# A change to a kernel

A Trainium2 kernel in raw Bass. Each change is traced through the code before it is run; then its result is given, and at the end why.

## The inputs

From the reference program:

~~~python
D_MODEL = 1024
BATCH = 1
SEQ = 256
DEPTH = 2
CHUNK = 64
Q_BLOCK = 128
HEAD_DIM = 64
SB_HEADS = 4
MLA_HEADS = 8
MLA_Q_RANK = 256
MLA_KV_RANK = 128
MLA_NOPE = 64
MLA_ROPE = 32
MLA_V = 64
ROPE_THETA = 10000.0
CK_HEADS = 4
CK_LEFT_CHUNKS = 8
REL_CLIP = 128
D_SB = SB_HEADS * HEAD_DIM
D_MLA = MLA_HEADS * MLA_V
D_CK = CK_HEADS * HEAD_DIM
D_MIX = D_SB + D_MLA + D_CK
IN_SIZES = (D_SB, D_SB, D_SB, MLA_Q_RANK, MLA_KV_RANK, MLA_ROPE, D_CK, D_CK, D_CK)
IN_COLS = sum(IN_SIZES)
IN_SPLITS = tuple(int(v) for v in np.cumsum(IN_SIZES)[:-1])
GROUP_SPLITS = (D_SB, D_SB + D_MLA)
D_FF = 2816
N_EXPERTS = 8
TOP_K = 2
N_DENSE = (DEPTH + 1) // 2
N_MOE = DEPTH // 2
EPS = 1e-6
NEG = -1e30
DEPTH_2 = 1
SSD_EXPAND = 2
D_INNER = SSD_EXPAND * D_MODEL
SSD_HEAD_DIM = 64
SSD_HEADS = D_INNER // SSD_HEAD_DIM
SSD_GROUPS = 8
D_STATE = 128
SSD_CONV = 4
SSD_CHUNK = 128
SSD_CONV_DIM = D_INNER + 2 * SSD_GROUPS * D_STATE
SSD_NORM_GROUP = D_INNER // SSD_GROUPS
ATTN_BLOCK = 128
def setup_inputs(seed=0):
    out = dict(first_inputs(seed))
    for name, value in second_inputs(seed + 1).items():
        if name != "x":
            out[name + "_2"] = value
    return out
def setup_inputs(seed=0):
    import zlib
    import numpy as np
    out = dict(_drawn_inputs(seed))
    spreads = {}
    factors = {'mla_q_norm': 2.801,
     'mla_q_qknorm': 3.122,
     'ck_q_qknorm': 3.772,
     'ck_k_qknorm': 3.929,
     'ssd_conv_b_2': 4.431,
     'q_norm_g_2': 8.0,
     'k_norm_g_2': 8.0,
     'ffn_conv_b_2': 4.606}
    for name, (base, spread) in spreads.items():
        noise = np.random.default_rng([zlib.crc32(name.encode()), seed]).standard_normal(out[name].shape)
        drawn = base * np.exp(spread * noise) if base else spread * noise
        out[name] = __import__('jax').numpy.asarray(drawn.astype(out[name].dtype))
    for name, factor in factors.items():
        out[name] = (out[name] * factor).astype(out[name].dtype)
    return out
~~~

## The kernel

This version passes the check below. Parts that the changes do not touch are left out, as marked.

~~~python
from contextlib import ExitStack, contextmanager
import numpy as np
import concourse.bass as bass
from concourse import mybir
F32 = mybir.dt.float32
FR = mybir.dt.float32r
I32 = mybir.dt.int32
ALU = mybir.AluOpType
ACT = mybir.ActivationFunctionType
AX = mybir.AxisListType
T, D, FF, NE = 256, 1024, 2816, 8
KT = D // 128
# ... lines 13 to 15 left out
RING = 4
NS = 4
HALF = 1024
EPS = 1e-6
# ... lines 20 to 27 left out
    for n0 in range(c0, c1, 512):
# ... lines 29 to 37 left out
        (key, name, idx, [(k, n0, 512) for k in range(FT - 4, FT)]) for n0 in (0, 512)]
def gate_up(key, gate, up, idx):
    out = []
    for n0 in range(0, FF, 512):
        n1 = min(FF, n0 + 512)
# ... lines 43 to 54 left out
        mod = ada(0, 2048, 6144) if l == 0 else []
# ... lines 56 to 89 left out
    for _, _, _, blocks in p:
# ... lines 91 to 93 left out
COLS = {}
# ... lines 95 to 131 left out
class Signal:
    def __init__(self, sem, again):
        self.sem, self.n, self.at, self.named, self.again = sem, 0, {}, set(), again
    def up(self, key=None, by=1):
# ... lines 136 to 138 left out
        return by
    def here(self, key):
        if self.again():
            return
        assert key not in self.named, key
        self.named.add(key)
        self.at[key] = self.n
class Unit:
    def __init__(self, K, e, done, own):
        self.K, self.e, self.done, self.own, self.held, self.q = K, e, done, own, {}, 0
    def wait_ge(self, signal, *keys):
        for key in keys:
            value = key if isinstance(key, int) else signal.at[key] if self.K.counted else 0
            if value > self.held.get(id(signal), 0):
                self.held[id(signal)] = value
                if self.e is not None:
                    self.e.wait_ge(signal.sem, value)
class Tensor(Unit):
    def __init__(self, K, e):
        super().__init__(K, e, K.pe, [K.pe])
        self.free = [[] for _ in range(8)]
    def take(self, b):
        for signal, key in self.free[b]:
            self.wait_ge(signal, key)
    def given(self, b, *when):
        self.free[b] = when
    def mm(self, out, lhsT, rhs, start, stop, done=None):
        inc = done is not None and self.done.up(done if done is not True else None)
        if self.e is not None:
            i = self.e.matmul(out, lhsT, rhs, start=start, stop=stop, skip_group_check=True)
            if inc:
                i.then_inc(self.done.sem, inc)
    def mm3(self, out, l, r, start, stop, done=None):
        self.mm(out, l[0], r[0], start, False)
        self.mm(out, l[0], r[1], False, False)
        self.mm(out, l[1], r[0], False, stop, done)
    def tr(self, out, in_, done=None):
# ... lines 176 to 181 left out
    def chunk(self):
        q = self.q
        self.q += 1
        if q in self.K.sum_before:
            pe_accsum(self.K, self, self.K.sum_before[q])
        self.wait_ge(self.K.lo, q + 1)
        blocks = self.K.chunks[q][1]
        cols = blocks[0][2] * len(blocks)
        return q, self.K.whi[:, q % NS, 0:cols], self.K.wlo[:, q % NS, 0:cols], blocks
class Vector(Unit):
    def __init__(self, K, e):
        super().__init__(K, e, K.dve, [K.dve, K.lo])
    def last(self):
        self.wait_ge(self.done, self.done.n)
    def ts(self, out, in0, s1, s2, op0, op1=None, key=None, own=True):
        if own:
            self.last()
        inc = self.done.up(key)
        if self.e is not None:
            i = self.e.tensor_scalar(out, in0, s1, None, op0) if op1 is None else self.e.tensor_scalar(out, in0, s1, s2, op0, op1)
            i.then_inc(self.done.sem, inc)
    def tt(self, out, a, b, op, key=None, own=True):
        if own:
            self.last()
        inc = self.done.up(key)
        if self.e is not None:
            self.e.tensor_tensor(out, a, b, op).then_inc(self.done.sem, inc)
    def stt(self, out, a, s, b, op0, op1, key=None, own=True):
        if own:
            self.last()
        inc = self.done.up(key)
        if self.e is not None:
            self.e.scalar_tensor_tensor(out=out, in0=a, scalar=s, in1=b, op0=op0, op1=op1).then_inc(self.done.sem, inc)
    def red(self, out, a, op, key=None, own=True, negate=False):
# ... lines 216 to 220 left out
    def copy(self, out, a, key=None, own=True):
# ... lines 222 to 226 left out
    def recip(self, out, a, key=None, own=True):
# ... lines 228 to 232 left out
    def scan(self, out, a, key=None, own=True):
# ... lines 234 to 238 left out
    def split_to(self, n):
        K = self.K
        while self.q < n:
            q = self.q
            self.q += 1
            m, blocks, at = K.chunks[q]
            for a in K.acc_before.get(q, ()):
                accumulate(K, self, a)
            if q in K.keep_before:
                dve_keep(K, self, K.keep_before[q])
            cols = blocks[0][2] * len(blocks)
            self.wait_ge(K.hi, q + 1)
            inc = K.lo.up()
            if self.e is not None:
                src, hi = K.ring[:, m % RING, at:at + cols], K.whi[:, q % NS, 0:cols]
                i = self.e.tensor_tensor(K.wlo[:, q % NS, 0:cols], src, hi.bitcast(F32), ALU.subtract)
                i.then_inc(K.lo.sem, inc)
    def rstd(self, y, ssq, n, dim, key=None, own=True):
        K = self.K
# ... lines 258 to 265 left out
class Scalar(Unit):
    def __init__(self, K, e):
        super().__init__(K, e, K.act, [K.act, K.hi])
    def last(self):
        self.wait_ge(self.done, self.done.n)
    def act(self, out, a, fn, key=None, own=True, scale=1.0, bias=0.0, accum=None):
        if own:
            self.last()
        inc = self.done.up(key)
        if self.e is not None:
            if fn == ACT.Copy:
                i = self.e.activation(out, a, fn, scale=scale)
            elif accum is None:
                i = self.e.activation(out, a, fn, scale=scale, bias=bias)
            else:
                i = self.e.activation(out, a, fn, scale=scale, bias=bias, accum_out=accum)
            i.then_inc(self.done.sem, inc)
    def split_to(self, n):
        K = self.K
        while self.q < n:
            q = self.q
            self.q += 1
            m, blocks, at = K.chunks[q]
            cols = blocks[0][2] * len(blocks)
            self.wait_ge(K.full[m % RING], 16 * (m // RING + 1))
            if q >= NS:
                self.wait_ge(K.pe, ("w", q - NS))
            inc = K.hi.up()
            if self.e is not None:
                i = self.e.activation(K.whi[:, q % NS, 0:cols], K.ring[:, m % RING, at:at + cols], ACT.Copy)
                i.then_inc(K.hi.sem, inc)
class Sync(Unit):
# ... lines 298 to 300 left out
    def load_to(self, n):
        K = self.K
        while self.m < n:
# ... lines 304 to 309 left out
            if self.e is not None:
# ... lines 311 to 313 left out
                src = K.wstream[off * 128:(off + cols) * 128].rearrange("(p c) -> p c", p=128)
                self.e.dma_start(K.ring[:, m % RING, 0:cols], src).then_inc(full.sem, inc)
def when_over(K, x, body, first=None, then=None):
    q = x.q
    def start(way):
        x.q, x.held = q, dict(held)
        if first is not None:
            first()
    def end(way):
        if then is not None:
            then(way)
    had = [s.n for s in x.own]
    held = dict(x.held)
    if x.e is None:
        start(True)
        body()
        end(True)
    else:
        v = x.e.value_load(K.count[0:1, 8:9], min_val=0, max_val=256)
        with x.e.If(v > 128):
            start(True)
# ... lines 335 to 340 stand in the diff
            for s, n in zip(x.own, had):
                s.n = n
            after = x.q
            start(False)
            assert head == [s.n for s in x.own]
            for s, n, m in zip(x.own, head, tail):
                if m > n:
# ... lines 348 to 353 stand in the diff
def groups(K, key, kt):
    out, parts, k = [], [], 0
# ... lines 356 to 363 left out
def accumulate(K, v, m):
# ... lines 365 to 368 left out
    for n, (k, _, _) in enumerate(blocks):
        w, c = K.ring[:, m % RING, 1024 * n:1024 * n + 1024], K.cact[:, k:k + 1]
        key = ("acc", m) if n == len(blocks) - 1 else None
        if k == 0:
            v.wait_ge(K.pe, ("accsum", g - 2) if g >= 2 else ("nf0", "t", 6))
# ... lines 374 to 383 left out
def dve_keep(K, v, g):
    v.wait_ge(K.pe, ("accsum", g))
    v.tt(K.mod[:, 1, 8 * g:8 * g + 8], K.ps[7][:, 0:8], K.col("ab1", 8 * g, 8), ALU.add, key=("keep", g))
def act_start(K, a):
    a.wait_ge(K.s_in, 80)
    a.act(K.cact[:, :], K.col("c", 0, 8), ACT.Silu, key="cact")
    a.act(K.rout[:, 0, :], K.col("router", 0, 64), ACT.Copy, key="rout_hi")
# ... lines 391 to 402 stand in the diff
    v.copy(K.posf[:, :], K.posi[:, :])
    for i in range(2):
        v.ts(ang[:, i, :], K.cst("invf"), K.posf[:, i:i + 1], None, ALU.mult)
    for t, (shift, quarter) in enumerate(((0.0, 0.0), (0.25, float(np.float32(np.pi / 2))))):
        v.ts(n[:, :, :], ang[:, :, :], float(np.float32(1 / (2 * np.pi))), shift, ALU.mult, ALU.add)
        v.ts(n[:, :, :], n[:, :, :], MAGIC, None, ALU.add)
        v.ts(n[:, :, :], n[:, :, :], MAGIC, None, ALU.subtract)
        if t:
            v.wait_ge(K.act, ("turn", 0))
        v.stt(r[:, :, :], n[:, :, :], -TWO_PI_1, ang[:, :, :], ALU.mult, ALU.add)
        v.stt(r[:, :, :], n[:, :, :], -TWO_PI_2, r[:, :, :], ALU.mult, ALU.add)
# ... lines 414 to 419 stand in the diff
        a.wait_ge(K.dve, after(i))
        a.act(K.xn[:, i, c0:c1], K.x[:, i, c0:c1], ACT.Square, scale=1.0 / 32, accum=K.ssq[:, 2 * p + i:2 * p + i + 1],
# ... lines 422 to 440 stand in the diff
    v.recip(rs, K.sd[:, 0:2])
# ... lines 442 to 464 stand in the diff
        pe.wait_ge(K.dve, (s, "lo", k))
    return block
def pe_turn(K, pe, s, src, nblk, last, by=None, banks=(4, 5, 6, 7), np_=128, first=0):
    for b0 in range(first, nblk, 2):
        b = banks[(b0 // 2) % len(banks)]
        pe.take(b)
        js = range(b0, min(nblk, b0 + 2))
        for h, j in enumerate(js):
            for i in range(2):
                o = 256 * h + 128 * i
                pe.tr(K.ps[b][0:np_, o:o + 128], src(j, i), done=(s, "t", b0) if j == js[-1] and i else None)
        pe.given(b, (by or K.dve, (s, last, js[-1])))
def turned(K, j, banks=(4, 5, 6, 7), np_=128):
    b = banks[(j // 2) % len(banks)]
    return K.ps[b][0:np_, 256 * (j % 2):256 * (j % 2) + 256]
def act_gained(K, a, s, hi, nblk, gain, banks=(4, 5, 6, 7)):
    for j in range(nblk):
        a.wait_ge(K.pe, (s, "t", j // 2 * 2))
        a.act(hi[:, j, :], turned(K, j, banks), ACT.Identity, scale=gain(j), key=(s, "hi", j), own=False)
def dve_gained(K, v, s, hi, lo, nblk, gain, banks=(4, 5, 6, 7)):
    for j in range(nblk):
        v.wait_ge(K.act, (s, "hi", min(j | 1, nblk - 1)))
        v.stt(lo[:, j, :], turned(K, j, banks), gain(j), hi[:, j, :].bitcast(F32), ALU.mult, ALU.subtract,
              key=(s, "lo", j), own=False)
def act_split_t(K, a, s, hi, nblk):
    for j in range(nblk):
        a.wait_ge(K.pe, (s, "t", j // 2 * 2))
        a.act(hi[:, j, :], turned(K, j), ACT.Copy, key=(s, "hi", j), own=False)
def dve_split_t(K, v, s, hi, lo, nblk):
# ... lines 494 to 517 stand in the diff
def pe_rows(K, pe, key, lhs, kt, banks=(0, 1, 2, 3), by=(("dve", 0), ("dve", 1)), block=None):
    at = 0
    for n0, n, parts in groups(K, key, kt):
# ... lines 521 to 525 left out
        for q in parts:
            q, hi, lo, blocks = pe.chunk()
# ... lines 528 to 535 left out
        for b, (who, i) in zip(use, by):
            pe.given(b, (K.act if who == "act" else K.dve, (key, n0, i)))
def row_groups(K, x, key, kt, banks=(0, 1, 2, 3)):
    at = 0
# ... lines 540 to 546 stand in the diff
    for n0, n, use in row_groups(K, a, key, kt):
        a.act(dst[:, 0, n0:n0 + n], K.ps[use[0]][:, 0:n], ACT.Copy, key=(key, n0, 0), own=False)
def dve_rows(K, v, key, dst, kt):
    for n0, n, use in row_groups(K, v, key, kt):
        v.copy(dst[:, 1, n0:n0 + n], K.ps[use[1]][:, 0:n], key=(key, n0, 1), own=False)
# ... lines 552 to 557 stand in the diff
            if gate:
                v.tt(K.rtmp[:, 0:n], K.ps[b][:, 0:n], K.gate[:, n0:n0 + n], ALU.mult, key=(key, n0, i))
                v.tt(xs, xs, K.rtmp[:, 0:n], ALU.add, key=mark)
            else:
                v.tt(xs, K.ps[b][:, 0:n], xs, ALU.add, key=(key, n0, i))
                if mark:
# ... lines 564 to 574 stand in the diff
    pe.wait_ge(K.act, "cact")
    for u in range(u0, u1):
        pe.take(7)
# ... lines 578 to 595 left out
def dve_mods(K, v, u0, u1):
    for u in range(u0, u1):
        v.wait_ge(K.pe, ("mod", 2 * u + 1))
# ... lines 599 to 609 left out
    for half in range(2):
# ... lines 611 to 621 left out
    for half in range(2):
# ... lines 623 to 629 left out
MERGED = ((0, 256), (256, 768), (768, 1024))
# ... lines 631 to 634 left out
    last = {}
# ... lines 636 to 642 left out
def mixer_jobs(K):
    sb = jobs(4, kind="sb", which=None, c0=0, q=heads64(K.sbq), k=heads64(K.sbk),
              v=lambda h, kb: K.proj[:, kb, SBV + 64 * h:SBV + 64 * h + 64])
    ck = jobs(4, kind="ck", which=0, c0=768, q=heads64(K.ckq), k=heads64(K.ckk), scale=0.125,
              bias=lambda h0, n, S: K.bias[:, h0:h0 + n, 256 - S:256],
# ... lines 648 to 690 left out
    for g, dst, src in turned_weights(K, x, job):
# ... lines 692 to 697 left out
    for g, dst, src in turned_weights(K, x, job):
# ... lines 699 to 706 left out
    for g, _, _ in turned_weights(K, x, job):
# ... lines 708 to 715 left out
    i, h0, n, which = job["i"], job["h0"], job["n"], job["which"]
    src = K.ps[6][:, 0:n * 64].rearrange("p (h d) -> p h d", h=n)
# ... lines 718 to 721 left out
        v.copy(d, src, key=(s, x, "o"), own=False)
# ... lines 723 to 726 left out
        v.copy(d, src, key=(s, x, "o"), own=False)
    else:
        v.tt(d, src, rden.unsqueeze(2).to_broadcast([128, n, 64]), ALU.mult, key=(s, x, "o"))
def dve_softmax(K, v, s, x, job):
    i, h0, n, S, which = job["i"], job["h0"], job["n"], job["S"], job["which"]
    p = weights_of(K, job, x % 2)
    if job["before"] is not None:
        v.wait_ge(K.pe, (s, job["before"], "turned"))
    for j in range(2):
        v.wait_ge(K.pe, (s, x, "s", j))
        src = K.ps[2 * (x % 2) + j][:, 0:n // 2 * S].rearrange("p (h s) -> p h s", h=n // 2)
# ... lines 738 to 740 left out
    i, h0, n, which = job["i"], job["h0"], job["n"], job["which"]
# ... lines 742 to 751 left out
    z, _, _ = stick(K, job)
    for j in range(2):
        a.wait_ge(K.pe, (s, x, "s", j))
        src = K.ps[2 * (x % 2) + j][:, 0:n // 2 * S].rearrange("p (h s) -> p h s", h=n // 2)
# ... lines 756 to 759 left out
        z, t, _ = stick(K, js[x])
        a.act(t, z, ACT.Abs, key=(s, x, "abs"), own=False)
    for x in SB:
        z, t, _ = stick(K, js[x])
        a.wait_ge(K.act, (s, x, "abs"))
        a.act(t, t, ACT.Exp, scale=-1.0, key=(s, x, "small"), own=False)
    for x in SB:
        z, t, _ = stick(K, js[x])
        a.wait_ge(K.act, (s, x, "small"))
        a.act(t, t, ACT.Ln, bias=1.0, key=(s, x, "ln"), own=False)
def act_stick(K, a, s, x, job):
    z, _, _ = stick(K, job)
    a.wait_ge(K.dve, (s, x, "log"))
    a.act(z, z, ACT.Exp, key=(s, x, "p"))
# ... lines 774 to 785 left out
    v.tt(z, z, mneg, ALU.add, key=(s, x, "log"))
def pe_attention(K, pe, s, x, js, between=None):
# ... lines 788 to 795 left out
def act_attention(K, a, s, x, js, between=None):
# ... lines 797 to 802 left out
def dve_attention(K, v, s, x, js, between=None):
# ... lines 804 to 811 left out
def act_head_norms(K, a, s, vs, n, d):
    for u, w in enumerate(vs):
        sq = (K.sbuf2, K.sbuf3)[u % 2][:, 0:n * d].rearrange("p (h d) -> p h d", h=n)
        a.wait_ge(K.dve, (s, "ss", u - 2) if u >= 2 else (s, "free"))
        a.act(sq, w, ACT.Square, key=(s, "sq", u), own=False)
def dve_head_norms(K, v, s, vs, n, d):
    K.dve.here((s, "free"))
    for u in range(len(vs)):
        sq = (K.sbuf2, K.sbuf3)[u % 2][:, 0:n * d].rearrange("p (h d) -> p h d", h=n)
        v.wait_ge(K.act, (s, "sq", u))
# ... lines 822 to 837 left out
        v.tt(b, x2, sin, ALU.mult, own=False)
        v.tt(c, x2, cos, ALU.mult, own=False)
        v.tt(d, x1, sin, ALU.mult, own=False)
        v.tt(x1, a, b, ALU.subtract)
        v.tt(x2, c, d, ALU.add, own=False, key=s if h0 + m == n else None)
# ... lines 843 to 845 left out
    def here(place):
        if l == 0:
            mods(at[0], at[0] + SPREAD[place])
            at[0] += SPREAD[place]
    return here
def pe_mixer(K, pe, l):
# ... lines 852 to 857 left out
    def turn(x):
        pe_turn_weights(K, pe, s, x, js[x])
# ... lines 860 to 863 left out
    pe.wait_ge(K.dve, (s, "low", "rows"))
# ... lines 865 to 912 left out
def act_turned(K, a, s, dst, nblk, np_=128, gain=None, banks=(4, 5, 6, 7)):
# ... lines 914 to 919 left out
def dve_turned(K, v, s, dst, nblk, gain, np_=128, banks=(4, 5, 6, 7)):
# ... lines 921 to 923 left out
def act_mixer(K, a, l):
# ... lines 925 to 928 left out
    def turn(x):
        act_turn_weights(K, a, s, x, js[x])
    if a.e is not None:
        a.e.dma_start(K.bias, K.bias_d[:, l, :, :]).then_inc(K.s_bias.sem, 16)
# ... lines 933 to 982 left out
        c0, c1 = MERGED[n]
# ... lines 984 to 993 left out
    def turn(x):
        dve_turn_weights(K, v, s, x, js[x])
# ... lines 996 to 1052 left out
        for n, (c0, c1) in enumerate(MERGED):
# ... lines 1054 to 1060 left out
def pe_gate_up(K, pe, s, key, lhs, tiles, at_part=None, block=None):
    for c, (n0, n, _) in enumerate(groups(K, key + "g", KT)):
        for which in range(2):
# ... lines 1064 to 1067 left out
            while k < KT:
                if at_part is not None:
                    at_part(pe.q - K.parts[key + "g"][0])
                q, hi, lo, blocks = pe.chunk()
# ... lines 1072 to 1085 left out
    K.bank[name] = 4 + K.turns % 2
# ... lines 1087 to 1097 left out
def hidden(K, s, hf, c, n, i):
    src = K.ps[K.bank.get((s, "ht", c, i), 4)][:, 0:n].rearrange("p (q t) -> p q t", t=128)
    return src, *(h[:, 4 * c:4 * c + n // 128, 128 * i:128 * i + 128] for h in hf)
def act_turn_hidden(K, a, s, hf, c, n, tiles, before):
    for i in range(tiles):
        src, hi, _ = hidden(K, s, hf, c, n, i)
# ... lines 1104 to 1106 left out
        a.act(hi, src, ACT.Copy, key=(s, "hhi", c, i), own=False)
def dve_turn_hidden(K, v, s, hf, c, n, tiles):
    for i in range(tiles):
        src, hi, lo = hidden(K, s, hf, c, n, i)
        v.wait_ge(K.act, (s, "hhi", c, i))
        v.tt(lo, src, hi.bitcast(F32), ALU.subtract, key=(s, "hlo", c, i), own=False)
def act_gate_up(K, a, s, key, tiles, hf, before=None, at_part=None):
    for c, (n0, n, parts) in enumerate(groups(K, key + "g", KT)):
# ... lines 1115 to 1125 left out
        last = groups(K, key + "u", KT)[c][2][-1]
        a.split_to(min(last + 1 + NS, K.fence(last)))
def dve_gate_up(K, v, s, key, tiles, hf, at_part=None):
    for c, (n0, n, parts) in enumerate(groups(K, key + "g", KT)):
        if c == 0 and at_part is not None:
            at_part()
        v.split_to(min(parts[-1] + 1 + NS, K.fence(parts[-1])))
# ... lines 1133 to 1139 stand in the diff
            v.wait_ge(K.pe, ("w", last))
            if c >= 2:
                v.wait_ge(K.pe, (s, "ht", c - 2, i))
            v.tt(K.hrow[tiles][:, c % 2, i, 0:n], K.ps[b][:, 0:n], K.sil[tiles][:, c % 2, i, 0:n], ALU.mult, key=(s, "h", c, i), own=False)
def pe_down(K, pe, s, key, lhs, tiles, banks, turned_by, at_part=None):
    for b in banks:
        pe.take(b)
    for d, q in enumerate(K.parts[key]):
        if at_part is not None:
            at_part(d)
        pe.wait_ge(K.dve, turned_by(max(k for k, _, _ in K.chunks[q][1])))
        q, hi, lo, blocks = pe.chunk()
        last = d == len(K.parts[key]) - 1
# ... lines 1153 to 1155 left out
        for j, i in order:
            k, n0, _ = blocks[j]
# ... lines 1158 to 1163 left out
        for half in range(2):
# ... lines 1165 to 1177 left out
    parts = K.parts["ffnd"]
# ... lines 1179 to 1181 left out
def dve_dense(K, v):
    def spread():
        v.split_to(K.parts["ffng"][0] + 3 + NS - 1)
        dve_broadcast(K, v, "g2", K.mod[:, 0, 40:48])
    dve_gate_up(K, v, "ff", "ffn", 2, K.hf, at_part=spread)
    parts = K.parts["ffnd"]
    v.split_to(parts[4] + NS - 1)
    dve_turn_hidden(K, v, "ff", K.hf, 5, 256, 2)
    v.wait_ge(K.act, ("g2", "gate", 0), ("g2", "gate", 1))
# ... lines 1191 to 1198 stand in the diff
            if gate:
                v.tt(K.rtmp[:, 0:512], K.ps[2 * i + half][:, :], K.gate[:, 512 * half:512 * half + 512], ALU.mult, key=(s, "y", i, half))
# ... lines 1201 to 1213 stand in the diff
    for k in range(KT):
        block(k)
        o = slice(8 * k, 8 * k + 8)
        pe.mm3(K.ps[0][0:8, 0:256], (K.rout[:, 0, o], K.rout[:, 1, o]), (K.hT[:, k, :], K.hTl[:, k, :]), k == 0, k == KT - 1,
               done="logits" if k == KT - 1 else None)
    pe.given(0, (K.dve, "logits"))
# ... lines 1220 to 1238 left out
    a.act(ex, ex, ACT.Exp, key="ex")
# ... lines 1240 to 1261 left out
    v.tt(ex, m2, m1, ALU.subtract, key="ex")
# ... lines 1263 to 1269 left out
    v.tt(gat, gat, t, ALU.add, key="gates")
# ... lines 1271 to 1274 left out
def dve_place(K, v, s, e, tile, u, free, pg_free):
    rank, sel, gat = K.route("rank"), K.route("sel"), K.route("gat")
    if free is not None:
        v.wait_ge(K.pe, free)
# ... lines 1279 to 1296 left out
def act_high(K, a, s, u, half, low, free):
# ... lines 1298 to 1300 left out
    if low is not None:
        a.wait_ge(K.dve, low)
# ... lines 1303 to 1306 left out
    if free is not None:
        a.wait_ge(K.pe, free)
# ... lines 1309 to 1319 left out
def act_keep(K, a, s, u, free):
    a.wait_ge(K.pe, (s, "PG"))
    if free is not None:
        a.wait_ge(K.pe, free)
    a.act(K.PT[:, u, :], K.ps[K.bank.get((s, "PG"), 4)][:, 0:256], ACT.Copy, key=(s, "PT"))
def pe_product(K, pe, s, u, n):
    i, half = n // 2, n % 2
# ... lines 1327 to 1332 left out
    i, half = n // 2, n % 2
# ... lines 1334 to 1336 left out
def dve_finish(K, v, s, u, parts, free, halves=(0, 1)):
    if free is not None:
        v.wait_ge(K.pe, free)
    for half in halves:
# ... lines 1341 to 1343 left out
def moe_marks(e, over=False):
# ... lines 1345 to 1359 left out
def pe_expert(K, pe, e, over=False):
    s, u, before, last = moe_marks(e, over)
    key = f"moe{e}" + "x" * over
# ... lines 1363 to 1385 left out
def act_expert(K, a, e, over=False):
    s, u, before, last = moe_marks(e, over)
    key = f"moe{e}" + "x" * over
# ... lines 1389 to 1392 left out
    act_gate_up(K, a, s, key, 1, K.hf1, before=last and (last, "down"), at_part=spread)
    parts = K.parts[key + "d"]
# ... lines 1395 to 1404 left out
def dve_expert(K, v, e, over=False):
    s, u, before, last = moe_marks(e, over)
    key = f"moe{e}" + "x" * over
    def at_up():
        first = K.parts[key + "g"][0]
# ... lines 1410 to 1418 left out
    dve_gate_up(K, v, s, key, 1, K.hf1, at_part=None if over else at_up)
    parts = K.parts[key + "d"]
# ... lines 1421 to 1433 left out
def pe_moe(K, pe):
    pe_routing(K, pe)
    pe.wait_ge(K.dve, ("nf1", "xn0"))
    pe.wait_ge(K.act, ("nf1", "xn1"))
# ... lines 1438 to 1442 left out
    K.pe.here(("e", 7, "products"))
    pe.wait_ge(K.dve, "most")
    def over(e):
        s, u, before, last = moe_marks(e, True)
        pe_gather(K, pe, s, 0)
# ... lines 1448 to 1454 stand in the diff
    for e in range(NE):
        act_expert(K, a, e)
    a.wait_ge(K.dve, "most")
    def over(e):
        s, u, before, last = moe_marks(e, True)
        act_gather(K, a, s, 0, before, last)
# ... lines 1461 to 1470 stand in the diff
    dve_gather(K, v, ("e", 0), 0, 0, 0, None, None)
    for e in range(NE):
# ... lines 1473 to 1475 left out
        s, parts = ("e", 7), K.parts["moe7d"]
        for half in range(2):
# ... lines 1478 to 1482 left out
    def over(e):
        s, u, before, last = moe_marks(e, True)
        dve_gather(K, v, s, e, 1, 0, before, last)
        dve_expert(K, v, e, True)
        dve_finish(K, v, s, 0, K.parts[f"moe{e}xd"], (before, "prod", 3))
        for n in range(4):
# ... lines 1489 to 1505 stand in the diff
    a.wait_ge(K.pe, ("w", q))
    a.act(dst, K.ps[j % 4][:, 0:256], ACT.Identity, scale=K.col(wname, (taps - 1) * n_blocks + b), bias=K.col(bname, b), key=(key, "tap", j))
def dve_conv(K, v, key, j, dst, wname, taps, b, n_blocks):
    q = K.parts[key][j]
    v.split_to(min(q + 1 + NS, K.fence(q)))
# ... lines 1511 to 1514 left out
def pe_project(K, pe, key, u0, u1, banks):
    for u in range(u0, u1):
# ... lines 1517 to 1519 left out
        for q in K.parts[key][2 * u:2 * u + 2]:
            q, hi, lo, blocks = pe.chunk()
# ... lines 1522 to 1528 left out
def act_project(K, a, key, u0, u1, banks, dsts, fn=ACT.Copy):
# ... lines 1530 to 1533 left out
        n0 = 256 * (u % (len(K.parts[key]) // 2 // len(dsts)))
# ... lines 1535 to 1541 left out
def pe_ssd(K, pe):
    a_, X, Brow, ET, st, xbc = K.dts[:, 1], K.X, K.Brow, K.ET, K.st, K.xbc
# ... lines 1544 to 1553 left out
    pe.wait_ge(K.act, "xbc")
# ... lines 1555 to 1594 left out
        by = (6, 7)[u % 2]
# ... lines 1596 to 1606 left out
def act_ssd(K, a):
    dt, a_, acs, tmp, eac, dec = (K.dts[:, q] for q in range(6))
    X, Brow, ET, st, xbc = K.X, K.Brow, K.ET, K.st, K.xbc
    for j in range(33):
        if j < 32:
            act_conv(K, a, "xbc", j, xbc[:, j, :], "cw", 4, "cb", j, 32)
        if j:
            a.wait_ge(K.dve, ("xbc", "conv", j - 1))
# ... lines 1615 to 1619 left out
    a.act(tmp, tmp, ACT.Exp, scale=-1.0)
    a.act(tmp, tmp, ACT.Ln, bias=1.0, key="dtlog")
# ... lines 1622 to 1641 left out
        a.act(E, E, ACT.Exp, key=("expE", u), own=False)
# ... lines 1643 to 1649 left out
    X, Brow, ET, st, xbc, XS, XD = K.X, K.Brow, K.ET, K.st, K.xbc, K.XS, K.XD
# ... lines 1651 to 1654 left out
    for n0, n, use in row_groups(K, v, "dt", KT):
# ... lines 1656 to 1695 left out
        ps = K.ps[(6, 7)[u % 2]]
# ... lines 1697 to 1727 left out
    for n0, n, use in row_groups(K, a, "z", KT):
# ... lines 1729 to 1738 left out
    for n0, n, use in row_groups(K, a, "gs", KT):
# ... lines 1740 to 1747 left out
    for n0, n, use in row_groups(K, v, "z", KT):
# ... lines 1749 to 1761 left out
    for n0, n, use in row_groups(K, v, "sproj", 16):
# ... lines 1763 to 1786 left out
        key = f"qkv{g + 1}" if g < 2 else "ga"
# ... lines 1788 to 1796 left out
        key, dsts, fn = (f"qkv{g + 1}", (K.rows0, K.rows1)[(g + 1) % 2], ACT.Copy) if g < 2 else ("ga", [K.gs], ACT.Sigmoid)
# ... lines 1798 to 1812 left out
        key = f"qkv{g + 1}" if g < 2 else "ga"
# ... lines 1814 to 1852 left out
    for n0, n, use in row_groups(K, v, "aproj", 4):
# ... lines 1854 to 1862 left out
def act_second_ffn(K, a):
    def high(j):
        a.wait_ge(K.dve, ("f2", "prod", j))
        a.act(K.hf[0][:, j, :], K.val[:, j % 2, :], ACT.Copy, key=("f2", "hi", j))
    for b in range(44):
        j = b // 2
        if j >= 2:
            a.wait_ge(K.dve, ("f2", "lo", j - 2))
# ... lines 1871 to 1880 left out
def dve_second_ffn(K, v):
    def product(j):
        v.wait_ge(K.act, ("f2", "silu", j))
        v.tt(K.val[:, j % 2, :], K.gat2[:, j % 2, :], K.val[:, j % 2, :], ALU.mult, key=("f2", "prod", j))
    def low(j):
        v.wait_ge(K.act, ("f2", "hi", j))
        v.tt(K.hf[1][:, j, :], K.val[:, j % 2, :], K.hf[0][:, j, :].bitcast(F32), ALU.subtract, key=("f2", "lo", j))
    for b in range(46):
        j = b // 2 - 1
        if j >= 0:
            q = K.parts["up2"][min(b, 43)]
            v.split_to(min(q + 1 + NS, K.fence(q)))
# ... lines 1893 to 1913 stand in the diff
    K.pe.here("gated")
# ... lines 1915 to 1940 stand in the diff
    act_gated(K, a)
    barrier(K, a, "gated")
# ... lines 1943 to 1949 stand in the diff
    dve_start(K, v)
    for l in range(2):
        if l:
            dve_root(K, v, f"nm{l}")
# ... lines 1954 to 1973 stand in the diff
    dve_gated(K, v)
    barrier(K, v, "gated")
# ... lines 1976 to 1982 stand in the diff
def sync_program(K, sp):
    for dst, src in ((K.colt[:, :], K.cols_d), (K.x[:, :, :], K.x_d.rearrange("(i p) d -> p i d", p=128)),
                     (K.posi[:, :], K.pos_d), (K.cstt[:, :], K.cst_d),
                     (K.rowt[:, :], K.rows_d[0].partition_broadcast(128))):
        if sp.e is not None:
            sp.e.dma_start(dst, src).then_inc(K.s_in.sem, 16)
# ... lines 1989 to 1998 left out
class Kernel:
# ... lines 2000 to 2014 left out
    def order_weights(self):
        first = [n for n, p in enumerate(self.plan) if p[0] == "xbc"][0]
# ... lines 2017 to 2026 left out
        for m, index in enumerate(self.slots):
            key, _, _, blocks = self.plan[index]
# ... lines 2029 to 2056 left out
    def fence(self, q):
        return min(f for f in self.fences if f > q)
    def sb(self, name, shape, dt=F32):
        return self.ctx.enter_context(self.nc.sbuf_tensor(name, shape, dt))
    def cst(self, name):
        a, n = CST[name]
        return self.cstt[:, a:a + n]
    def col(self, name, j=0, n=1):
        a, _ = COLS[name]
        return self.colt[:, a + j:a + j + n]
# ... lines 2067 to 2072 left out
    def memory(self):
        K, sb, nc, ctx = self, self.sb, self.nc, self.ctx
        K.ring = sb("ring", [128, RING, SLOT])
        with ExitStack() as c:
            stick = c.enter_context(nc.sbuf_tensor("stick", [128, 3072], F32))
# ... lines 2078 to 2107 left out
        K.dts = sb("dts", [128, 6, 2, 32])
        K.arow = sb("arow", [128, 32])
# ... lines 2110 to 2116 stand in the diff
        K.rtmp2 = aux[:, 512:1536].rearrange("p (b n) -> p b n", b=2)
        K.rtmp4 = aux[:, 512:1536].rearrange("p (b n) -> p b n", b=4)
# ... lines 2119 to 2123 left out
        with ExitStack() as c:
            K.hf = [c.enter_context(nc.sbuf_tensor(n, [128, FT, T], FR)) for n in ("hf", "hfl")]
# ... lines 2126 to 2164 left out
def build(nc, args):
    with ExitStack() as ctx:
# ... lines 2167 to 2175 left out
        def _(e):
            sync_program(K, Sync(K, e))
        @block.tensor
        def _(e):
            tensor_program(K, Tensor(K, e))
        @block.vector
        def _(e):
            vector_program(K, Vector(K, e))
        @block.scalar
        def _(e):
# ... lines 2186 to 2253 left out
~~~

## The check

Each version is built for the chip and then run in the instruction-level simulator with its race detector on. The run must end, and the outputs must be finite and agree with the reference within bounds. A version can fail by a data race, a semaphore race, a deadlock, NaN or inf, wrong values, a read of memory that it has not written, or a refusal by the build. The simulator fills memory that was never written with NaN and refuses most reads of bytes that still belong to an earlier tile. The race detector takes semaphore waits and drains, with what follows from them, as order. Queue order serves between TensorE's matmuls and transposes, except in the row-tile case below; on another engine it does not order a compute instruction's write after an earlier compute instruction's read, whatever the distance. It also counts as data races, when nothing orders them, two engines on one PSUM bank and 32-partition quadrant, reads included; two matmuls from different row tiles of one tiling mode into one bank and quadrant; and two Pool instructions in which different Q7 cores both read or both write the same 16 partitions, the cores being counted from each operand's start partition. A wait on an engine's compute instruction covers its earlier compute instructions. Most reads of SBUF or PSUM bytes last written under another tensor's name are refused, padding included.

## Change 1, to the kernel above

~~~diff
--- before.py
+++ after.py
@@ -335,6 +335,7 @@
             head = [s.n for s in x.own]
             body()
             tail = [s.n for s in x.own]
+            behind = x.q
             end(True)
         with x.e.Else():
             K.again = True
@@ -348,6 +349,7 @@
                     x.e.wait_ge(s.sem, n)
                     x.e.sem_inc(s.sem, m - n)
                 s.n = m
+            x.q = behind
             end(False)
             K.again, x.q = False, after
     x.held = held
@@ -391,12 +393,13 @@
     for n, dst in enumerate((K.sin, K.cos)):
         a.wait_ge(K.dve, ("angle", n))
         a.act(dst[:, :, :], K.angr[:, :, :], ACT.Sin, key=("turn", n))
-    for p in range(2):
-        act_squares(K, a, "nm0", p, 512 * p, 512 * p + 512, lambda i: "rout_lo")
+    act_squares(K, a, "nm0", 0, 0, 512, lambda i: "inputs")
     act_root_ahead(K, a)
+    act_last_squares(K, a, "nm0", 512, lambda i: "inputs")
     act_root(K, a, "nm0")
 def dve_start(K, v):
     v.wait_ge(K.s_in, 80)
+    K.dve.here("inputs")
     v.wait_ge(K.act, "rout_hi")
     v.tt(K.rout[:, 1, :], K.col("router", 0, 64), K.rout[:, 0, :].bitcast(F32), ALU.subtract, key="rout_lo")
     ang, n, r = K.ang, K.angn, K.angr
@@ -414,6 +417,7 @@
         v.stt(r[:, :, :], n[:, :, :], -TWO_PI_3, r[:, :, :], ALU.mult, ALU.add)
         v.ts(r[:, :, :], r[:, :, :], quarter, 3.1415925, ALU.add, ALU.min)
         v.ts(r[:, :, :], r[:, :, :], -3.1415925, None, ALU.max, key=("angle", t))
+    dve_eps(K, v, "nm0")
     dve_root(K, v, "nm0")
 def act_squares(K, a, s, p, c0, c1, after):
     for i in range(2):
@@ -422,19 +426,18 @@
               key=(s, "sq", p, i), own=False)
 def act_root_ahead(K, a):
     a.act(K.sd[:, 2:3], K.cst("ones")[:, 0:1], ACT.Sqrt, own=False)
-def act_root(K, a, s, meanwhile=None):
-    a.wait_ge(K.dve, (s, "eps"))
-    a.last()
+def act_last_squares(K, a, s, c0, after):
     for i in range(2):
+        a.wait_ge(K.dve, after(i))
+        a.act(K.xn[:, i, c0:D], K.x[:, i, c0:D], ACT.Square, scale=1.0 / 32, accum=K.ssq[:, 2 + i:3 + i], key=(s, "sq", 1, i), own=False)
+        a.wait_ge(K.dve, (s, "eps"))
+        a.last()
         a.act(K.sd[:, i:i + 1], K.ssq[:, 2 + i:3 + i], ACT.Sqrt, bias=K.ssq[:, i:i + 1], key=(s, "sd") if i else None, own=False)
-    if meanwhile is not None:
-        meanwhile()
-    a.wait_ge(K.dve, (s, "rs"))
-    a.act(K.dg[:, 1, :], K.cst("ident"), ACT.Identity, scale=K.rs[:, 1:2], key=(s, "dg1"), own=False)
+def dve_eps(K, v, s):
+    v.wait_ge(K.act, (s, "sq", 0, 1))
+    v.ts(K.ssq[:, 0:2], K.ssq[:, 0:2], EPS, None, ALU.add, key=(s, "eps"))
 def dve_root(K, v, s):
     ms, t, rs = K.r_v[:, 0:2], K.r_t[:, 0:2], K.rs[:, 0:2]
-    v.wait_ge(K.act, (s, "sq", 0, 1))
-    v.ts(K.ssq[:, 0:2], K.ssq[:, 0:2], EPS, None, ALU.add, key=(s, "eps"))
     v.wait_ge(K.act, (s, "sq", 1, 1))
     v.tt(ms, K.ssq[:, 0:2], K.ssq[:, 2:4], ALU.add)
     v.wait_ge(K.act, (s, "sd"))
@@ -442,23 +445,30 @@
     v.stt(t, rs, -0.5, ms, ALU.mult, ALU.mult)
     v.tt(t, t, rs, ALU.mult)
     v.stt(rs, t, 1.5, rs, ALU.add, ALU.mult, key=(s, "rs"))
-    v.ts(K.dg[:, 0, :], K.cst("ident"), K.rs[:, 0:1], None, ALU.mult, key=(s, "dg0"))
+def act_root(K, a, s):
+    a.wait_ge(K.pe, (s, "along"))
+    a.act(K.along, K.ps[ALONG[s]][:, 0:256], ACT.Copy, key=(s, "along"), own=False)
 def act_rows_normed(K, a, s):
     a.act(K.xn[:, 1, :], K.x[:, 1, :], ACT.Identity, scale=K.rs[:, 1:2], key=(s, "xn1"), own=False)
 def dve_rows_normed(K, v, s):
     v.ts(K.xn[:, 0, :], K.x[:, 0, :], K.rs[:, 0:1], None, ALU.mult, key=(s, "xn0"), own=False)
-def pe_norm_t(K, pe, s, low=False):
-    pe.wait_ge(K.dve, (s, "dg0"))
-    pe.wait_ge(K.act, (s, "dg1"))
-    for b0 in range(0, KT, 2):
-        b = 4 + b0 // 2
-        pe.take(b)
-        for j in (b0, b0 + 1):
-            for i in range(2):
-                o = 256 * (j - b0) + 128 * i
-                pe.mm(K.ps[b][:, o:o + 128], K.x[:, i, 128 * j:128 * j + 128], K.dg[:, i, :], True, True,
-                      done=(s, "t", b0) if j > b0 and i else None)
-        pe.given(b, (K.dve, (s, "lo" if low else "v", b0 + 1)))
+TURNED = {"n1": (2, 3, 6, 7)}
+ALONG = {"nm0": 3, "nf0": 2, "nm1": 2, "nf1": 2, "n1": 4, "n2": 2}
+def pe_norm_t(K, pe, s, halves=((0, 8),), way=None):
+    banks = TURNED.get(s, (4, 5, 6, 7))
+    for p, (j0, j1) in enumerate(halves):
+        for i in range(2):
+            pe.wait_ge(K.dve, after_rows(s, p if len(halves) > 1 else 1, i, way))
+        pe_turn(K, pe, s, lambda j, i: K.x[:, i, 128 * j:128 * j + 128], j1, "v", banks=banks, first=j0)
+    b = ALONG[s]
+    pe.take(b)
+    pe.wait_ge(K.dve, (s, "rs"))
+    for i in range(2):
+        pe.mm(K.ps[b][:, 128 * i:128 * i + 128], K.rs[:, i:i + 1].to_broadcast([128, 128]), K.cst("ident"), True, True,
+              done=(s, "along") if i else None)
+    pe.given(b, (K.act, (s, "along")))
+def after_rows(s, p, i, way):
+    return "inputs" if s == "nm0" else (("x" if way else "e", 7), "add", 2 * i + p) if s == "n1" else (s, "x", p, i)
 def ready(K, pe, s):
     def block(k):
         pe.wait_ge(K.act, (s, "hi", k))
@@ -494,24 +504,33 @@
     for j in range(nblk):
         v.wait_ge(K.act, (s, "hi", min(j | 1, nblk - 1)))
         v.tt(lo[:, j, :], turned(K, j), hi[:, j, :].bitcast(F32), ALU.subtract, key=(s, "lo", j), own=False)
-def act_mod_t(K, a, s):
+def act_mod_t(K, a, s, shift=None):
     for j in range(KT):
         a.wait_ge(K.dve, (s, "v", j))
-        a.act(K.hT[:, j, :], K.rtmp4[:, j % 4, :], ACT.Copy, key=(s, "hi", j), own=False)
+        if shift is None:
+            a.act(K.hT[:, j, :], K.rtmp4[:, j % 4, :], ACT.Copy, key=(s, "hi", j), own=False)
+        else:
+            a.act(K.hT[:, j, :], K.rtmp4[:, j % 4, :], ACT.Identity, bias=shift[:, j:j + 1], key=(s, "hi", j), own=False)
 def dve_mod_scale(K, v, layer, which, gain):
     v.stt(K.sc[:, :], K.mod[:, layer, 8 * which + 8:8 * which + 16], 1.0, K.col(gain, 0, 8), ALU.add, ALU.mult)
     v.last()
-def dve_mod_t(K, v, s, layer, which):
-    shift = K.mod[:, layer, 8 * which:8 * which + 8]
+def shift_of(K, layer, which):
+    return K.mod[:, layer, 8 * which:8 * which + 8]
+def dve_mod_t(K, v, s, scale, shift=None):
     def low(j):
         v.wait_ge(K.act, (s, "hi", j))
-        v.tt(K.hTl[:, j, :], K.rtmp4[:, j % 4, :], K.hT[:, j, :].bitcast(F32), ALU.subtract, key=(s, "lo", j), own=False)
+        src, hi = K.rtmp4[:, j % 4, :], K.hT[:, j, :].bitcast(F32)
+        if shift is None:
+            v.tt(K.hTl[:, j, :], src, hi, ALU.subtract, key=(s, "lo", j), own=False)
+        else:
+            v.stt(K.hTl[:, j, :], src, shift[:, j:j + 1], hi, ALU.add, ALU.subtract, key=(s, "lo", j), own=False)
+    v.wait_ge(K.act, (s, "along"))
     for j in range(KT):
         v.wait_ge(K.pe, (s, "t", j // 2 * 2))
         if j >= 4:
             v.wait_ge(K.dve, (s, "lo", j - 4))
-        v.ts(K.rtmp4[:, j % 4, :], turned(K, j), K.sc[:, j:j + 1], shift[:, j:j + 1], ALU.mult, ALU.add,
-             key=(s, "v", j), own=False)
+        v.stt(K.rtmp4[:, j % 4, :], turned(K, j, TURNED.get(s, (4, 5, 6, 7))), scale[:, j:j + 1], K.along, ALU.mult, ALU.mult,
+              key=(s, "v", j), own=False)
         if j:
             low(j - 1)
     low(KT - 1)
@@ -540,7 +559,7 @@
     for n0, n, parts in groups(K, key, kt):
         use = (banks[at % len(banks)], banks[(at + 1) % len(banks)])
         at += 2
-        x.split_to(min(parts[-1] + (parts[-1] != K.parts[key][-1]) + NS, K.fence(parts[-1])))
+        x.split_to(min(parts[-1] + NS + (-1 if parts[-1] == K.parts[key][-1] else 1), K.fence(parts[-1])))
         x.wait_ge(K.pe, ("w", parts[-1]))
         yield n0, n, use
 def act_rows(K, a, key, dst, kt):
@@ -552,6 +571,8 @@
 COPIES = (("act", 0), ("dve", 1))
 def dve_residual(K, v, key, kt, gate, s):
     for n0, n, use in row_groups(K, v, key, kt):
+        if n0 == 768:
+            dve_eps(K, v, s)
         for i, b in enumerate(use):
             xs = K.x[:, i, n0:n0 + n]
             mark = {512: (s, "x", 0, i), 768: (s, "x", 1, i)}.get(n0)
@@ -564,11 +585,10 @@
                     K.dve.here(mark)
 def act_residual(K, a, key, s):
     parts = K.parts[key]
-    a.split_to(min(parts[-3] + 1 + NS, K.fence(parts[-1])))
+    a.split_to(min(parts[-1] + NS - 1, K.fence(parts[-1])))
     act_squares(K, a, s, 0, 0, 768, lambda i: (s, "x", 0, i))
     act_root_ahead(K, a)
-    a.split_to(min(parts[-1] + NS, K.fence(parts[-1])))
-    act_squares(K, a, s, 1, 768, 1024, lambda i: (s, "x", 1, i))
+    act_last_squares(K, a, s, 768, lambda i: (s, "x", 1, i))
 def hrows(K):
     return lambda k, i: (K.hT[:, k, 128 * i:128 * i + 128], K.hTl[:, k, 128 * i:128 * i + 128])
 def pe_mods(K, pe, u0, u1):
@@ -1133,7 +1153,7 @@
         if c:
             dve_turn_hidden(K, v, s, hf, c - 1, 512, tiles)
         last = groups(K, key + "u", KT)[c][2][-1]
-        v.split_to(min(last + 1 + NS, K.fence(last)))
+        v.split_to(min(last + NS + (n == 512), K.fence(last)))
         for i in range(tiles):
             b = 2 * (c % 2) + 1 if tiles == 1 else 2 + i
             v.wait_ge(K.act, (s, "sil", c, i))
@@ -1191,8 +1211,10 @@
     dve_mod_scale(K, v, 1, 0, "nm1")
     dve_down(K, v, "ff", parts, True, "nm1")
 def dve_down(K, v, s, parts, gate, norm):
+    v.split_to(min(parts[-1] + NS - 1, K.fence(parts[-1])))
     for half in range(2):
-        v.split_to(min(parts[-1] + (NS if half else NS - 1), K.fence(parts[-1])))
+        if half and norm:
+            dve_eps(K, v, norm)
         for i in range(2):
             v.wait_ge(K.pe, ("w", parts[-3]) if half == 0 else ("w", parts[-1]) if i else (s, "first tile"))
             xs = K.x[:, i, 512 * half:512 * half + 512]
@@ -1201,13 +1223,11 @@
                 v.tt(xs, xs, K.rtmp[:, 0:512], ALU.add, key=(norm, "x", half, i))
             else:
                 v.tt(xs, K.ps[2 * i + half][:, :], xs, ALU.add, key=(s, "y", i, half))
-                K.dve.here((norm, "x", half, i))
 def act_down(K, a, parts, norm):
     a.split_to(min(parts[-1] + NS - 1, K.fence(parts[-1])))
     act_squares(K, a, norm, 0, 0, 512, lambda i: (norm, "x", 0, i))
     act_root_ahead(K, a)
-    a.split_to(min(parts[-1] + NS, K.fence(parts[-1])))
-    act_squares(K, a, norm, 1, 512, 1024, lambda i: (norm, "x", 1, i))
+    act_last_squares(K, a, norm, 512, lambda i: (norm, "x", 1, i))
 def pe_routing(K, pe):
     pe.take(0)
     block = ready(K, pe, "nf1")
@@ -1448,7 +1468,9 @@
         pe_expert(K, pe, e, True)
         for n in range(4):
             pe_product(K, pe, s, 0, n)
-    when_over(K, pe, lambda: [over(e) for e in range(NE)])
+    def turn(way):
+        pe_norm_t(K, pe, "n1", ((0, 4), (4, 8)), way)
+    when_over(K, pe, lambda: [over(e) for e in range(NE)], then=turn)
 def act_moe(K, a):
     act_routing(K, a)
     act_gather(K, a, ("e", 0), 0, None, None)
@@ -1461,10 +1483,10 @@
         act_expert(K, a, e, True)
     def squares(way):
         by = ("x", 7) if way else ("e", 7)
-        for p in range(2):
-            act_squares(K, a, "n1", p, 512 * p, 512 * p + 512, lambda i: (by, "add", 2 * i + p))
-            if p == 0:
-                act_root_ahead(K, a)
+        a.split_to(K.parts["xbc"][0] + 2)
+        act_squares(K, a, "n1", 0, 0, 512, lambda i: (by, "add", 2 * i))
+        act_root_ahead(K, a)
+        act_last_squares(K, a, "n1", 512, lambda i: (by, "add", 2 * i + 1))
     when_over(K, a, lambda: [over(e) for e in range(NE)], then=squares)
 def dve_moe(K, v):
     dve_routing(K, v)
@@ -1489,17 +1511,26 @@
             dve_add(K, v, s, n)
     when_over(K, v, lambda: [over(e) for e in range(NE)], first=end)
 def pe_cols(K, pe, key, n_blocks, last, block, banks=(0, 1, 2, 3)):
+    def product(part, j, k):
+        q, hi, lo, _ = part
+        o = slice(128 * k, 128 * k + 128)
+        pe.mm3(K.ps[banks[j % len(banks)]][:, 0:256], (hi[:, o], lo[:, o]), (K.hT[:, k, :], K.hTl[:, k, :]), k == 0, k == KT - 1,
+               done=("w", q) if k == KT - 1 else None)
+    parts = {}
     for j in range(n_blocks):
-        b = banks[j % len(banks)]
-        pe.take(b)
-        q, hi, lo, _ = pe.chunk()
-        for k in range(KT):
-            o = slice(128 * k, 128 * k + 128)
-            if j == 0:
+        pe.take(banks[j % len(banks)])
+        parts[j] = pe.chunk()
+        if j == 1:
+            for k in range(KT):
                 block(k)
-            pe.mm3(K.ps[b][:, 0:256], (hi[:, o], lo[:, o]), (K.hT[:, k, :], K.hTl[:, k, :]), k == 0, k == KT - 1,
-                   done=("w", q) if k == KT - 1 else None)
-        pe.given(b, (K.dve, (key, last, j)))
+                product(parts[0], 0, k)
+                product(parts[1], 1, k)
+        elif j:
+            for k in range(KT):
+                product(parts[j], j, k)
+        if j:
+            for u in (j - 1, j) if j == 1 else (j,):
+                pe.given(banks[u % len(banks)], (K.dve, (key, last, u)))
 def act_conv(K, a, key, j, dst, wname, taps, bname, b, n_blocks):
     q = K.parts[key][j]
     a.split_to(min(q + 1 + NS, K.fence(q)))
@@ -1893,21 +1924,20 @@
             (low if b % 2 else product)(j)
         if b < 44:
             dve_conv(K, v, "up2", b, (K.val if b % 2 else K.gat2)[:, b // 2 % 2, :], "fw", 3, b // 2 + 22 * (b % 2), 44)
-    dve_down(K, v, "f2", K.parts["down2"], False, "out")
+    dve_down(K, v, "f2", K.parts["down2"], False, None)
 def tensor_program(K, pe):
     pe.wait_ge(K.s_in, 80)
     pe_mods(K, pe, 0, 4)
     for l in range(2):
-        pe_norm_t(K, pe, f"nm{l}")
+        pe_norm_t(K, pe, f"nm{l}", ((0, 4), (4, 8)) if l else ((0, 8),))
         pe_mixer(K, pe, l)
         K.pe.here(("mixed", l))
-        pe_norm_t(K, pe, f"nf{l}")
+        pe_norm_t(K, pe, f"nf{l}", ((0, 6), (6, 8)))
         if l == 0:
             pe_dense(K, pe)
         else:
             pe_moe(K, pe)
         K.pe.here(("ffn", l))
-    pe_norm_t(K, pe, "n1", low=True)
     pe_ssd(K, pe)
     K.pe.here("ssd")
     pe_gated(K, pe)
@@ -1915,26 +1945,26 @@
     pe_windows(K, pe)
     pe_merge(K, pe)
     K.pe.here("second")
-    pe_norm_t(K, pe, "n2", low=True)
+    pe_norm_t(K, pe, "n2", ((0, 6), (6, 8)))
     pe_second_ffn(K, pe)
 def scalar_program(K, a):
     act_start(K, a)
     for l in range(2):
         if l:
             act_root(K, a, f"nm{l}")
-        act_mod_t(K, a, f"nm{l}")
+        act_mod_t(K, a, f"nm{l}", shift_of(K, l, 0))
         if l:
             barrier(K, a, ("ffn", 0))
         act_mixer(K, a, l)
         act_root(K, a, f"nf{l}")
-        act_mod_t(K, a, f"nf{l}")
+        act_mod_t(K, a, f"nf{l}", shift_of(K, l, 3))
         barrier(K, a, ("mixed", l))
         if l == 0:
             act_dense(K, a)
         else:
             act_moe(K, a)
-    act_root(K, a, "n1", lambda: a.split_to(K.parts["xbc"][0] + 1))
-    act_gained(K, a, "n1", K.hT, KT, lambda j: K.col("n1", j))
+    act_root(K, a, "n1")
+    act_mod_t(K, a, "n1")
     barrier(K, a, ("ffn", 1))
     act_ssd(K, a)
     barrier(K, a, "ssd")
@@ -1943,7 +1973,7 @@
     act_windows(K, a)
     act_merge(K, a)
     act_root(K, a, "n2")
-    act_gained(K, a, "n2", K.hT, KT, lambda j: K.col("n2", j))
+    act_mod_t(K, a, "n2")
     barrier(K, a, "second")
     act_second_ffn(K, a)
 def vector_program(K, v):
@@ -1954,20 +1984,22 @@
         else:
             dve_mods(K, v, 0, 4)
             dve_mod_scale(K, v, 0, 0, "nm0")
-        dve_mod_t(K, v, f"nm{l}", l, 0)
+        dve_mod_t(K, v, f"nm{l}", K.sc, shift_of(K, l, 0))
         if l:
             barrier(K, v, ("ffn", 0))
         dve_mixer(K, v, l)
         dve_root(K, v, f"nf{l}")
-        dve_mod_t(K, v, f"nf{l}", l, 3)
+        dve_mod_t(K, v, f"nf{l}", K.sc, shift_of(K, l, 3))
         barrier(K, v, ("mixed", l))
         if l == 0:
             dve_dense(K, v)
         else:
             dve_moe(K, v)
+    dve_eps(K, v, "n1")
+    v.split_to(K.parts["xbc"][0] + 1)
     dve_root(K, v, "n1")
-    v.split_to(K.parts["xbc"][0] + 1)
-    dve_gained(K, v, "n1", K.hT, K.hTl, KT, lambda j: K.col("n1", j))
+    v.split_to(K.parts["xbc"][0] + 2)
+    dve_mod_t(K, v, "n1", K.col("n1", 0, 8))
     barrier(K, v, ("ffn", 1))
     dve_ssd(K, v)
     barrier(K, v, "ssd")
@@ -1976,7 +2008,7 @@
     dve_windows(K, v)
     dve_merge(K, v)
     dve_root(K, v, "n2")
-    dve_gained(K, v, "n2", K.hT, K.hTl, KT, lambda j: K.col("n2", j))
+    dve_mod_t(K, v, "n2", K.col("n2", 0, 8))
     barrier(K, v, "second")
     dve_second_ffn(K, v)
     K.dve.here("end")
@@ -2110,7 +2142,7 @@
         K.gate = sb("gate", [128, D])
         K.modrow = sb("modrow", [128, 2, 512])
         K.cbm = sb("cbm", [128, 2, 128])
-        K.dg = K.cbm
+        K.along = K.cbm.rearrange("p b t -> p (b t)")
         K.sd = sb("sd", [128, 4])
         aux = sb("aux", [128, 2560])
         K.rtmp = aux[:, 0:512]
~~~

### Trace

**Step 1. The hunks in order.**
- `when_over` records `behind = x.q` after the If body and sets it before `end(False)`.
- `act_start`, `dve_start`: squares keyed on `"inputs"`; new `act_last_squares` and `dve_eps`.
- `act_root` now copies PSUM bank `ALONG[s]` into `K.along`; the diagonal `K.dg` goes.
- `pe_norm_t` transposes raw `K.x` through `pe_turn` into banks (4,5,6,7), or (2,3,6,7) for n1. It then broadcasts `K.rs` by matmul into bank `ALONG[s]`.
- `act_mod_t`, `dve_mod_t`: scale times `K.along`, shift applied later; `K.rtmp4`, `K.hT`, `K.hTl`.
- `row_groups`, `act_residual`, `dve_gate_up`, `dve_down`, `act_down`: split counts move; `dve_eps` inserted.
- `pe_moe` gains `then=turn`, which runs `pe_norm_t` for n1 inside both branches; `act_moe` splits chunks in `squares`.
- `pe_cols` interleaves the first two blocks.
- The programs drop `pe_norm_t(K, pe, "n1", low=True)`; n1 and n2 use `dve_mod_t`.
- `K.along` is `K.cbm` flattened to [128, 256].

**Step 2. `behind`.** After the If body `x.q` holds the chunk count including the overflow chunks, and `end(True)` may move it on. In the Else, `start(False)` puts `x.q` back, the semaphores are padded from `head` to `tail`, `s.n = m`, and `x.q = behind`. `end(False)` then issues the same chunks with the same counts as `end(True)`. The final `x.q = after` agrees with it. For the scalar engine, `a.split_to(K.parts["xbc"][0] + 2)` in `squares` therefore raises `K.hi` equally in both branches. The counts close.

**Step 3. Root chain, nm0.** Scalar: squares 0 and 1 of half 0, the dummy Sqrt, square (1,0), then a wait on `(s, "eps")`. Vector: `dve_eps` waits `(s, "sq", 0, 1)`, which scalar issued before its wait, so no cycle. Each Sqrt of `act_last_squares` follows `a.last()`, so the accumulators have landed. `dve_root` waits `(s, "sq", 1, 1)` and `(s, "sd")`. `"inputs"` is marked at vector count 0, so a wait on it is empty, but tensor, scalar and vector each wait `s_in` at 80 themselves. `K.x` is therefore loaded.

**Step 4. The broadcast matmul.** `lhsT = K.rs[:, i:i + 1].to_broadcast([128, 128])`, moving operand identity: out[m, n] = sum over k of rs[k] * ident[k, n] = rs[n], which is the per-token factor along the free dimension. Output is 128 columns at 128*i, 256 fp32 in one bank. Every matmul is `start=True`, and the second clears only written-bits, not the first half's data, as the Trainium skill's PSUM page states. Nothing accumulates afterwards, so both halves stand.

**Step 5. `K.along` and `rtmp4` lifetimes.** Scalar writes `K.along` after `(s, "along")` from tensor, which itself waited `(s, "rs")` on vector. That vector instruction follows the previous norm's reads of `K.along`, and a wait covers earlier instructions. For j = 4 `dve_mod_t` overwrites slot 0: `low(0)` waited `(s, "hi", 0)`, so scalar's read is over, and `(s, "lo", 0)` is waited for vector's own read. For j = 7 the slot is 3, guarded by lo 3. The vector instruction has one PSUM tensor input, `turned`, with `K.along` in SBUF, which the PSUM page permits. The first SSD write of `K.cbm` is in left-out lines.

**Step 6. Split counts.** `dve_down` splits to parts[-1]+3 up front, so the last chunk split is parts[-1]+2, needing `("w", parts[-2])` of tensor through scalar's `("w", q - NS)`: q-4 = parts[-1]-2. Tensor reaches that without any vector result that this function makes after that split. `pe_cols` for xbc takes two chunks before its first product; vector and scalar both split to xbc[0]+2 before the mod loop, which covers chunks xbc[0] and xbc[0]+1. That suffices.

**Step 7. `pe_moe`'s `then=turn`: what state does the Else see?** At emission the If arm is traced first: `body()`, then `end(True)`, which calls `pe_norm_t(K, pe, "n1", ((0, 4), (4, 8)), True)`. `pe_turn` runs b0 = 0, 2 on banks 2, 3, then b0 = 4, 6 on banks 6, 7. After each, `pe.given(b, (by or K.dve, (s, last, js[-1])))` sets:
- free[2] = (dve, ("n1","v",1));
- free[3] = (dve, ("n1","v",3));
- free[6] = (dve, ("n1","v",5));
- free[7] = (dve, ("n1","v",7)).

`pe.given(b, (K.act, (s, "along")))` sets free[4].

Then the Else arm is traced. `start` restores only `x.q, x.held = q, dict(held)`; the semaphore counts are restored by `s.n = n`. Does anything restore `pe.free`? `Tensor.free` is set in `__init__` and by `given`, which has no test of `again`. `when_over` never names it, and neither does `turn`. So it stays as the If arm left it.

**Step 8. The Else arm run by hand.** Tensor pads its semaphore to `tail`, waits `(("e", 7), "add", 0)` and `"add", 2`, then `pe.take(2)`. That emits a wait on dve for ("n1","v",1). `held` was put back to the value before the branch, and this key's count is above every earlier one, so the wait is not elided. Counts are known from the first pass through `signal.at[key]`.

Vector produces ("n1","v",1) in `dve_mod_t`, after `v.wait_ge(K.act, (s, "along"))` and `v.wait_ge(K.pe, (s, "t", 0))`. Scalar's along copy waits tensor's `(s, "along")`, which comes after all transposes. Tensor's ("n1","t",0) is issued only after `take(2)` returns. Tensor waits for vector, and vector waits for scalar and tensor: a closed cycle with no other increment.

**Step 9. Which arm runs?** The If runs when `v > 128`, the largest expert load. 256 tokens with TOP_K = 2 over 8 experts average 64 per expert, so the Else is the ordinary path. A common shift in the modulated rows could skew routing past 128, and no printed line gives the count. In the If arm the takes use the overflow body's keys, which precede, so that arm has no such cycle.

**Step 10. Remaining places.** `after_rows` picks `("e", 7)` in the Else and `("x", 7)` in the If, matching the branch actually taken. `pe_cols` gives banks 0 and 1 at j = 1, both after their products; at j = 4 `take(0)` waits that key. No fault there.

**Step 11. Weighing.** One fault stands: the Else arm's `pe.take` on banks that the If arm's own transposes marked as given. It stops the run on every schedule in which no expert exceeds 128 tokens, the likely case. No race or unwritten read was found to come earlier. The forecast is a hang at norm n1 after the expert layer; a pass remains only if the inputs overload an expert and the If arm is taken.

Verdict before the run: it deadlocks (chance of passing: 22 in 100).

### Result

The version deadlocked.

~~~text
DeadlockException: Deadlock detected!
simulate(): machine quiescent with 49 timeline(s) still parked — deadlock:
  core 0 I-13158: parked on SemWait { wait: SyncWait { sync_type: semaphore, id: 102, ant_name: Some("dve_done"), wait_mode: sem_ge_imm, wait_value: Some(1061), wait_reg: None }, receive_overhead_ns: 29 }
  core 0 I-1
~~~

## Trying a fix

Steps 7 and 8 found it: `pe.free` survives into the Else arm. The wait for `dve_done` at 1061 fits `pe.take(2)` on ("n1","v",1); the cut message does not name I-13158's engine. Both arms need the banks as the overflow body left them.

~~~diff
--- before.py
+++ after.py
@@ -1469,5 +1469,9 @@
         for n in range(4):
             pe_product(K, pe, s, 0, n)
+    free = []
     def turn(way):
+        if way:
+            free.extend(pe.free)
+        pe.free = list(free)
         pe_norm_t(K, pe, "n1", ((0, 4), (4, 8)), way)
     when_over(K, pe, lambda: [over(e) for e in range(NE)], then=turn)
~~~

`turn(True)` saves the bank list after the overflow body and `turn(False)` starts from it, so no take names a later n1 result. In the Else arm, keys of the body are reached by each engine's padding, which first waits for `head`. Banks 0, 1 and 5 keep marks valid after either arm. The main risk is a second fault behind the hang, in left-out loading or split lines; a pass is likelier than not. Chance of passing: 80 in 100.

The patched version passed the check.

The pass confirms that the inherited bank list closed the Else arm on itself; the patched version was not run on a chip. The patch cures that: the Else takes fall back on marks that padding reaches. No order is added and nothing of the change is given up. It covers only `pe_moe`; saving and restoring the list in `when_over` would protect any later hook that gives banks.

## Why change 1 failed

The rule comes from the code: both arms are traced into one program, so a wait emitted in one arm must name something that this arm can reach without passing the wait first. Before the change `when_over` had no hook for tensor here, and `pe_norm_t` for n1 was traced once, after both arms, so no take in the Else arm read what the If arm had left in `pe.free`.

A chip taking the Else arm would hang too, since the wait can never be met; not run.

The trace in hindsight. The forecast was right, and by the real cause. Steps 7 and 8 decided it.

Step 6 is false in "needing `("w", parts[-2])`": the last chunk split is parts[-1]+2, less NS = 4 gives parts[-1]-2, which is parts[-3] where the chunks are consecutive. Its conclusion does not depend on it.

Step 9 left the arm taken to a likelihood. The deadlock fits the Else arm, though the message prints no expert count. Step 5 left the SSD write of `K.cbm` to unprinted lines; the patched version's pass raises no objection to it in the simulator.

To carry over. When instructions are moved into a hook that a builder traces once per branch, list every piece of builder state that the hook changes, bank-free records as well as counters, and check that whatever the second branch reads from it names only what that branch can reach; where it does not, reset it before the second branch is traced.
